# A change to a kernel

A Trainium2 kernel in raw Bass. Each change is traced through the code before it is run; then its result is given, and at the end why.

## The inputs

From the reference program:

~~~python
D_MODEL = 1024
BATCH = 1
SEQ = 512
DEPTH = 1
HGRN_HEADS = 4
HGRN_DK = 128
HGRN_DV = 128
HGRN_WIDTH = HGRN_HEADS * HGRN_DV
HGRN_CHUNK = 64
ATT_HEADS = 8
ATT_DH = 64
ATT_WIDTH = ATT_HEADS * ATT_DH
IDX_HEADS = 8
IDX_DIM = 64
TOPK_MAX = 256
Q_BLOCK = 128
N_BUCKETS = 32
MAX_DISTANCE = 128
MIX_WIDTH = HGRN_WIDTH + ATT_WIDTH
FFN_HIDDEN = -(-8 * D_MODEL // (3 * 256)) * 256
EPS = 1e-6
PROJ_SIZES = (HGRN_HEADS * HGRN_DK,
              HGRN_HEADS * HGRN_DK,
              HGRN_WIDTH,
              HGRN_WIDTH,
              ATT_WIDTH,
              ATT_WIDTH,
              ATT_WIDTH,
              IDX_HEADS * IDX_DIM,
              IDX_DIM,
              IDX_HEADS)
PROJ_TOTAL = sum(PROJ_SIZES)
PROJ_SPLITS = tuple(int(v) for v in np.cumsum(PROJ_SIZES)[:-1])
kernel_name = "hymba_hgrn2_dsa_sandwich_block"
_drawn_inputs = setup_inputs
def setup_inputs(seed: int = 0) -> dict:
    key = jax.random.key(seed)
    ks = jax.random.split(key, 14)
    f32 = jnp.float32
    n = lambda k, shape, s: jax.random.normal(k, shape, f32) * s
    return {
        "x": n(ks[0], (BATCH, SEQ, D_MODEL), 1.0),
        "w_in": n(ks[1], (DEPTH, D_MODEL, PROJ_TOTAL), D_MODEL ** -0.5),
        "lb_logits": n(ks[2], (DEPTH + 1, HGRN_HEADS * HGRN_DK), 0.5),
        "hgrn_gnorm": 1.0 + n(ks[3], (DEPTH, HGRN_DV), 0.1),
        "rel_bias": n(ks[4], (N_BUCKETS, ATT_HEADS), 0.5),
        "w_o": n(ks[5], (DEPTH, MIX_WIDTH, D_MODEL), MIX_WIDTH ** -0.5),
        "norm_pre_mix": 1.0 + n(ks[6], (DEPTH, D_MODEL), 0.1),
        "norm_post_mix": 1.0 + n(ks[7], (DEPTH, D_MODEL), 0.1),
        "norm_pre_ffn": 1.0 + n(ks[8], (DEPTH, D_MODEL), 0.1),
        "norm_post_ffn": 1.0 + n(ks[9], (DEPTH, D_MODEL), 0.1),
        "w_gate": n(ks[10], (DEPTH, D_MODEL, FFN_HIDDEN), D_MODEL ** -0.5),
        "w_up": n(ks[11], (DEPTH, D_MODEL, FFN_HIDDEN), D_MODEL ** -0.5),
        "w_down": n(ks[12], (DEPTH, FFN_HIDDEN, D_MODEL), FFN_HIDDEN ** -0.5),
    }
def setup_inputs(seed=0):
    import zlib
    import numpy as np
    out = dict(_drawn_inputs(seed))
    spreads = {}
    factors = {}
    for name, (base, spread) in spreads.items():
        noise = np.random.default_rng([zlib.crc32(name.encode()), seed]).standard_normal(out[name].shape)
        drawn = base * np.exp(spread * noise) if base else spread * noise
        out[name] = __import__('jax').numpy.asarray(drawn.astype(out[name].dtype))
    for name, factor in factors.items():
        out[name] = (out[name] * factor).astype(out[name].dtype)
    return out
~~~

## The kernel

This version passes the check below. Parts that the changes do not touch are left out, as marked.

~~~python
from contextlib import ExitStack
import numpy as np
import concourse.bass as bass
from concourse import mybir
P = 128
F32 = mybir.dt.float32
F32R = mybir.dt.float32r
U32 = mybir.dt.uint32
ALU = mybir.AluOpType
ACT = mybir.ActivationFunctionType
HEADS_A, DK = 4, 128
HEADS_B, DH = 8, 64
TOPK_MAX = 256
N_BUCKETS, MAX_DISTANCE = 32, 128
EPS = 1e-6
# ... lines 16 to 25 left out
def hymba_layer(nc, x, w_in, lb_logits, hgrn_gnorm, rel_bias, w_o, norm_pre_mix, norm_post_mix,
                norm_pre_ffn, norm_post_ffn, w_gate, w_up, w_down, onehot, out):
    _, S, D = x.shape
    F = w_gate.shape[2]
    TB = S // P
    KT = D // P
    FT = F // P
    W = HEADS_A * DK
    TOP = min(TOPK_MAX, S // 4)
    assert (S, D, W, TB, KT, FT, TOP) == (512, 1024, 512, 4, 8, 22, 128)
    CH = KT * 256
# ... lines 37 to 39 left out
    grow = nc.dram_tensor("bias_row", [HEADS_B, S + P], F32, kind="Internal").ap()
    vscr = nc.dram_tensor("odd_v_rows", [TB // 2, P, W], F32, kind="Internal").ap()
    vmir = nc.dram_tensor("odd_v_rows_mirror", [TB // 2, P, W], F32, kind="Internal").ap()
    gscr = nc.dram_tensor("bias_by_distance", [HEADS_B, P, NEAR + P], F32, kind="Internal").ap()
    SEG = {"f": W, "q": 0, "i": 2 * W, "g": 3 * W, "aq": 4 * W, "ak": 5 * W, "av": 6 * W, "iq": 7 * W}
    chunks = [("iq", 0), ("iq", 1), ("ikw", 0)]
    chunks += [(s, c) for s in ("f", "q", "i", "av", "g", "aq", "ak") for c in range(2)]
    J_WO = len(chunks)
    chunks += [("wo", c) for c in range(KT // 2)]
# ... lines 49 to 51 left out
    J_DN = len(chunks)
    chunks += [("down", c) for c in range(FT // 2)]
    NCH = len(chunks)
    IKW = DH + HEADS_B
    groups = []
    for j in range(J_WO):
        for m in range(1 if chunks[j][0] == "ikw" else 2):
            groups.append((j, chunks[j][0], chunks[j][1], m))
    first_group = {}
    for g, (j, kind, c, m) in enumerate(groups):
        first_group.setdefault(kind, g)
    LEVELS = [1, 2, 4, 8, 16, 32, 64]
    G_L0 = first_group["i"] + 1
    LEVEL_AT = {G_L0 + l: l for l in range(len(LEVELS))}
    G_DIAG = G_L0 - 1
    G_ENDS, G_OFF, G_REC, G_YNORM, G_YTURN, G_YGATE = (G_L0 + len(LEVELS) + n for n in (0, 1, 2, 4, 8, 9))
    PAIRS = [(c, s) for c in range(TB) for s in range(c)]
    AHEAD = 3
    G_TOPK = first_group["f"] + 2
    UNITS = TB * HEADS_B
    DOTS = (TB - 1) * HEADS_B
    TURN_LAG, PV_LAG = 3, 5
    EARLY = HEADS_B - 2
    unit_order = [(b, h) for b in range(TB) for h in range(HEADS_B)]
    unit_order[EARLY:EARLY + 4] = [(1, 0), (1, 1), (0, EARLY), (0, EARLY + 1)]
    TURN_BANK = (4, 6, 4, 2)
    with ExitStack() as ctx:
        def sb(name, shape, dt=F32):
            return ctx.enter_context(nc.sbuf_tensor(name, shape, dt))
        def sem(name):
            return ctx.enter_context(nc.semaphore(name))
        PS = ctx.enter_context(nc.psum_tensor("PS", [P, 8, 512], F32))
        hT_hi = sb("hT_hi", [P, KT, S], F32R)
        hT_lo = sb("hT_lo", [P, KT, S], F32R)
        raw = sb("raw", [P, 2, CH])
# ... lines 87 to 92 left out
        with ExitStack() as low:
            low.enter_context(nc.sbuf_tensor("A1_front", [P, 6144], F32))
            QK = low.enter_context(nc.sbuf_tensor("QK", [P, 3, HEADS_B, S], F32R))
# ... lines 96 to 98 left out
        ff = sb("ff", [P, FT, 2, S], F32R)
# ... lines 100 to 104 left out
        iw = sb("iw", [P, TB, HEADS_B])
        ss = sb("ss", [P, 40])
        ms = sb("ms", [P, 40])
        rstd = sb("rstd", [P, 40])
        mhalf = sb("mhalf", [P, 16])
# ... lines 110 to 114 left out
        far = sb("far", [P, HEADS_B])
# ... lines 116 to 121 left out
        QS, QX, KS = QK[:, 0], QK[:, 1], QK[:, 2]
# ... lines 123 to 140 left out
        x2 = A2[:, 0:4096].rearrange("p (t d) -> p t d", t=TB)
        bT = A2[:, 4096:6144]
        DECAY = {1: bT}
        at = 2048
# ... lines 145 to 148 left out
        oh_sb, tab, g_sb = A2[0:N_BUCKETS, 4096:4736], A2[0:N_BUCKETS, 4736:4744], A2[0:HEADS_B, 4768:5408]
# ... lines 150 to 153 left out
        gain_out = A2[:, 6144:7168]
        raw_ikw = A2[:, 7296:7296 + KT * IKW]
        Bh = A2[:, 0:4096].rearrange("p (h c) -> p h c", h=HEADS_B)
        junk = a1(18432, 1024)
        junk_mid = a1(10240, 1024)
# ... lines 159 to 165 left out
        s_hi_half = sem("first_w_hi_half")
        s_lo_half = sem("first_w_lo_half")
        s_hi = sem("w_hi_ready")
        s_lo = sem("w_lo_ready")
# ... lines 170 to 175 stand in the diff
        s_dve = sem("dve_chain")
        s_const = sem("const_ready")
        s_hx = sem("h_ready")
        s_hps = sem("hT_psum")
# ... lines 180 to 213 left out
        s_o = sem("hgrn_o_psum")
        s_half = sem("half_of_squares")
        s_ya = sem("hgrn_o_sbuf")
        s_yn = sem("hgrn_y_normed")
# ... lines 218 to 223 stand in the diff
        s_ptp = sem("probsT_psum")
        s_pts = [sem("probsT_sbuf_even"), sem("probsT_sbuf_odd")]
        s_pv = sem("pv_done")
        s_yb = sem("attention_y_normed")
# ... lines 228 to 239 left out
        s_dn = sem("down_psum")
# ... lines 241 to 244 left out
        def block_done(i):
# ... lines 246 to 248 left out
            return b if h == HEADS_B - 1 and b < TB - 1 else None
        def qk_bank(i):
            return 6 if i % 3 == 2 and i < EARLY else QK_BANK[i % 3]
        def ended(b):
            return unit_order.index((b, HEADS_B - 1)) + 1
        def indexer_beside(g):
            n = (g - first_group["f"]) * KT - 6
            return range(min(max(n, 0), DOTS), min(max(n + KT, 0), DOTS))
        def level_bank(l, p):
            return 4 + 2 * (l % 2) + p
        def last_of_chunk(g):
            return g + 1 == len(groups) or groups[g + 1][0] != groups[g][0]
        def evacuated(eng, g):
            eng.wait_ge(s_ev[g % 4], g // 4 + 1)
        NORMS = [("in", t) for t in range(TB)] + [("hgrn", 0)]
        for t in range(TB):
            NORMS += [("mix", t), ("ffn", t)]
        NORMS += [("out", t) for t in range(TB)]
        def norm(kind, t):
            return NORMS.index((kind, t)) + 1
# ... lines 269 to 274 left out
        def used(eng, j):
            if j < J_WO:
                eng.wait_ge(s_proj, sum(g[0] <= j for g in groups))
            elif j < J_FF:
                eng.wait_ge(*((s_wo, TB) if j >= J_FF - 2 else (s_rows, j - J_WO + 1)))
            elif j < J_DN:
                eng.wait_ge(s_gu, 2 * (j - J_FF + 1))
            else:
                eng.wait_ge(s_rows, KT // 2 - 2 + j - J_DN + 1)
        def raw_src(j):
# ... lines 285 to 287 left out
            if kind in ("wo", "down"):
                src = wo if kind == "wo" else wd
                return src[c * 2 * P:(c + 1) * 2 * P, :].rearrange("(k p) n -> p k n", p=P)
            if kind in ("i", "av"):
                return wi[c * 4 * P:(c + 1) * 4 * P, SEG[kind]:SEG[kind] + W].rearrange("(k p) n -> p k n", p=P)
            src = {"gate": wg, "up": wu}.get(kind, wi)
            lo = c * 256 + SEG.get(kind, 0)
            return src[:, lo:lo + 256].rearrange("(k p) n -> p k n", p=P)
# ... lines 296 to 298 left out
        def raw_view(j):
            if j == J_IKW:
                return raw_ikw.rearrange("p (k n) -> p k n", k=KT)
            return view(raw[:, ring_of(j) % 2, :], j)
# ... lines 303 to 316 left out
        def w_split(j):
            if w_slot(j) == 2:
                return view(w_x[:, 0, :], j), view(w_x[:, 1, :], j)
            return view(w_hi[:, w_slot(j), :], j), view(w_lo[:, w_slot(j), :], j)
        def view(t, j):
            kind = chunks[j][0]
            if kind == "ikw":
                return t[:, 0:KT * IKW].rearrange("p (k n) -> p k n", k=KT)
            return t.rearrange("p (k n) -> p k n", k={"wo": 2, "down": 2, "i": KT // 2, "av": KT // 2}.get(kind, KT))
# ... lines 326 to 342 left out
        def _(sp):
# ... lines 344 to 347 left out
            for j in range(1, NCH):
                if j == J_IKW:
                    sp.dma_start(raw_view(j), raw_src(j)).then_inc(s_ikw, 16)
                    continue
# ... lines 352 to 354 left out
            for t in range(TB):
                for half in range(2):
                    c = slice(half * 512, (half + 1) * 512)
                    sp.wait_ge(s_fin, 2 * t + half + 1)
                    sp.dma_start(out_d[t * P:(t + 1) * P, c], x2[:, t, c]).then_inc(s_out, 16)
            sp.wait_ge(s_out, 16 * 2 * TB)
        @block.gpsimd
        def _(pool):
            n_chain = [0]
            def link(ins):
# ... lines 365 to 370 stand in the diff
            link(pool.memset(ident[:, :], 0.0))
            pool.affine_select(out=ident[:, :], in_=ident[:, :], compare_op=ALU.not_equal, fill=1.0, base=0,
                               pattern=[[-1, P]], channel_multiplier=1).then_inc(s_const, 1)
            pool.memset(ones_row, 1.0).then_inc(s_ones, 1)
# ... lines 375 to 381 stand in the diff
                    v = lmask[:, l, e, :].rearrange("p (n z) -> p n z", z=z)
                    link(pool.affine_select(out=v, in_=v, compare_op=ALU.is_ge, fill=0.0, base=first,
                                            pattern=[[-2 * z, 64 // z], [0, z]], channel_multiplier=step))
                    link(pool.affine_select(out=v, in_=v, compare_op=ALU.is_ge, fill=0.0, base=z - 1 - first,
                                            pattern=[[2 * z, 64 // z], [0, z]], channel_multiplier=-step))
            link(pool.memset(mirror[:, :], 0.0))
            link(pool.affine_select(out=mirror[:, :], in_=mirror[:, :], compare_op=ALU.not_equal, fill=1.0, base=1 - P,
                                    pattern=[[1, P]], channel_multiplier=1))
            link(pool.memset(M0[:, :], 0.0))
# ... lines 391 to 393 left out
            pool.dma_start(gscr, grow[:, S - NEAR:S + P].unsqueeze(1).to_broadcast([HEADS_B, P, NEAR + P])).then_inc(s_gst, 16)
# ... lines 395 to 402 left out
            for i, z in enumerate(LEVELS):
                halves = DECAY[z].rearrange("p (n u) -> p n u", u=2)
                pool.tensor_tensor(DECAY[2 * z].unsqueeze(2), halves[:, :, 0:1], halves[:, :, 1:2], ALU.mult).then_inc(s_T, 1)
# ... lines 406 to 413 left out
            for h in range(HEADS_B):
# ... lines 415 to 417 left out
            pool.tensor_copy(Bh[:, :, 0:S - NEAR], far[:, :].unsqueeze(2).to_broadcast([P, HEADS_B, S - NEAR])
# ... lines 419 to 421 left out
                pool.dma_start(gain_mid[:, a, :], gain[0, :].partition_broadcast(P)).then_inc(s_mid, 16)
            pool.wait_ge(s_ss, norm("hgrn", 0))
            inv_root(16, 16, DK)
# ... lines 425 to 430 stand in the diff
                b, h = unit_order[u]
                n = (b + 1) * P
                if h == 0 and b:
# ... lines 434 to 439 left out
                pool.tensor_tensor(BM[u % 3][:, 0:n], Bh[:, h, (TB - 1 - b) * P:S], M, ALU.add).then_inc(s_bm, 1)
            pool.wait_ge(s_bm, UNITS)
            for t in range(TB):
# ... lines 443 to 455 stand in the diff
                raw_landed(act, j)
                slot_free(act, j)
                act.activation(w_split(j)[0], raw_view(j), ACT.Copy).then_inc(s_hi, 1)
            def turn_hi(n, banks, t):
                act.wait_ge(s_hps, n + 1)
                act.activation(hT_hi[:, :, t * P:(t + 1) * P],
                               PS[:, banks:banks + 2, :].rearrange("p a (k t) -> p (a k) t", t=P),
                               ACT.Copy).then_inc(s_hhi, 1)
# ... lines 464 to 469 left out
            def square_in(t):
# ... lines 471 to 473 left out
                act.activation(ya[:, 0:D], xin[:, t, :], ACT.Square, accum_out=ss[:, t:t + 1]).then_inc(s_sq, 1)
                act.wait_ge(s_sq, t + 1)
                act.activation(ms[:, t:t + 1], ss[:, t:t + 1], ACT.Copy, scale=1.0 / D, bias=EPS).then_inc(s_ss, 1)
            def split_first(m):
                raw_landed(act, 0)
                cols = slice(m * P, (m + 1) * P)
                act.activation(w_split(0)[0][:, :, cols], raw_view(0)[:, :, cols], ACT.Copy).then_inc(s_hi if m else s_hi_half, 1)
            square_in(0)
            square_in(1)
            turn_hi(0, TURN_BANK[0], 0)
            square_in(2)
            act.wait_ge(s_gps, 1)
            act.activation(g_sb[:, 0:S], PS[0:HEADS_B, 0, :], ACT.Copy)
            act.activation(g_sb[:, S:S + P], PS[0:HEADS_B, 1, 0:P], ACT.Copy).then_inc(s_gsb, 1)
            turn_hi(1, TURN_BANK[1], 1)
# ... lines 489 to 491 left out
            turn_hi(2, TURN_BANK[2], 2)
            turn_hi(3, TURN_BANK[3], 3)
            split(1)
# ... lines 495 to 498 left out
            def evac(g):
# ... lines 500 to 504 left out
                if kind in ("iq", "aq"):
                    if kind == "aq":
                        act.wait_ge(s_o, TB)
                    for e in range(2):
                        scale = DH ** -0.5 if kind == "aq" else 1.0
                        act.activation(QS[0:DH, 2 * h + e, :], ps[e * DH:(e + 1) * DH, :], ACT.Copy, scale=scale)
                        act.activation(QX[DH:P, 2 * h + e, :], ps[e * DH:(e + 1) * DH, :], ACT.Copy,
                                       scale=scale).then_inc(s_sth, 1)
                elif kind == "ak":
                    for e in range(2):
                        act.activation(KS[0:DH, 2 * h + e, :], ps[e * DH:(e + 1) * DH, :], ACT.Copy).then_inc(s_sth, 1)
                elif kind == "ikw":
                    act.wait_ge(s_hx, TB)
                    act.activation(KS[0:DH, 0, :], ps[0:DH, :], ACT.Copy)
                    act.activation(iwT[DH:IKW, :], ps[DH:IKW, :], ACT.Copy).then_inc(s_sth, 2)
                elif kind == "f":
                    if g == first_group["f"]:
# ... lines 522 to 525 left out
                elif kind == "i":
                    if c == 1:
                        even, odd = (first_group["i"] + 2 * m) % 4, (first_group["i"] + 2 * m + 1) % 4
                        act.activation(V[:, 2 * m * W:(2 * m + 1) * W], PS[:, even, :], ACT.Copy).then_inc(s_ev[even], 1)
                        act.activation(Vn[:, m, :], PS[:, odd, :], ACT.Copy).then_inc(s_ev[odd], 1)
                    if (c, m) == (1, 1):
                        for i in range(4):
                            evacuated(act, first_group["i"] + i)
                        act.dma_start(vscr.rearrange("m p n -> p m n"), Vn).then_inc(s_vs, 16)
                else:
                    for t in (2 * m, 2 * m + 1) if c == 1 else ():
                        b = (first_group["av"] + t) % 4
                        act.activation(av[:, t * W:(t + 1) * W], PS[:, b, :], ACT.Copy).then_inc(s_ev[b], 1)
            def level_operands(l):
# ... lines 540 to 543 left out
                act.activation(late(l).rearrange("p (n z) -> p n z", z=z), upper(A, z)[:, :, 1, :], ACT.Copy)
                for e in range(2):
                    o = act.activation(rows_of(early(l), z, e), early_rows(kT, z, e), ACT.Copy)
                o.then_inc(s_Z, 1)
            def y_hi_a(h):
                if h == 0:
                    act.wait_ge(s_yg, TB)
                    used(act, J_WO - 1)
                act.activation(hT_hi[:, h, :], hb(gT, h), ACT.Copy).then_inc(s_yhi, 1)
            def y_hi_b(b):
                act.wait_ge(s_ybt, b + 1)
                act.activation(hT_hi[:, 4:8, b * P:(b + 1) * P],
                               PS[:, 6, :].rearrange("p (k t) -> p k t", t=P), ACT.Copy).then_inc(s_yhi, 1)
            def attend(i):
                if i < UNITS:
# ... lines 559 to 561 left out
                    act.activation(Pb[i % 4][:, 0:n], Pb[i % 4][:, 0:n], ACT.Exp, bias=nm[:, i:i + 1],
                                   accum_out=sm[:, b * HEADS_B + h:b * HEADS_B + h + 1]).then_inc(s_ex, 1)
                if (i - TURN_LAG) % 2 == 0 and TURN_LAG <= i < UNITS + TURN_LAG:
                    turned_to_sbuf(act, i - TURN_LAG, lambda o, p: act.activation(o, p, ACT.Copy))
# ... lines 566 to 570 left out
            for g, (j, kind, c, m) in enumerate(groups):
# ... lines 572 to 576 left out
                    act.activation(rl[u % 2][:, 0:n], PS[:, 4 + u % 2, 0:n], ACT.Relu).then_inc(s_rl, 1)
                if j + 2 == AHEAD and last_of_chunk(g):
                    split(j + 2)
                if g + 1 == len(groups):
# ... lines 581 to 587 stand in the diff
                if g == G_OFF:
                    for i in range(len(PAIRS)):
                        act.wait_ge(s_off, i + 1)
                        act.activation(So[:, i, :], PS[:, 4 + i % 4, :], ACT.Copy).then_inc(s_ofs, 1)
                if g == G_YNORM:
                    act.wait_ge(s_ya, TB)
                    for i in range(16):
                        if i == 8:
                            o.then_inc(s_half, 1)
                            act.wait_ge(s_half, 1)
# ... lines 598 to 603 stand in the diff
            split(J_WO + 1)
# ... lines 605 to 627 stand in the diff
            turn_hi(TB + 2, 4, 2)
            turn_hi(TB + 3, 6, 3)
            for i in range(FT // 2):
                split(J_FF + 2 * i + 2)
# ... lines 632 to 636 left out
                act.wait_ge(s_fr, 2 * i + 1)
                act.activation(ff[:, 2 * i, 0, :], fraw[0], ACT.Copy).then_inc(s_fhi, 1)
                split(J_FF + 2 * i + 3)
                act.wait_ge(s_fr, 2 * i + 2)
# ... lines 641 to 651 stand in the diff
            def link(ins):
                n_chain[0] += 1
                ins.then_inc(s_dve, 1)
                dve.wait_ge(s_dve, n_chain[0])
            def split(j):
                dve.wait_ge(s_hi, j + 1)
                hi, lo = w_split(j)
                dve.tensor_tensor(lo, raw_view(j), hi.bitcast(F32), ALU.subtract).then_inc(s_lo, 1)
            def turn_lo(n, banks, t):
                dve.wait_ge(s_hhi, n + 1)
                dve.tensor_tensor(hT_lo[:, :, t * P:(t + 1) * P],
                                  PS[:, banks:banks + 2, :].rearrange("p a (k t) -> p (a k) t", t=P),
                                  hT_hi[:, :, t * P:(t + 1) * P].bitcast(F32), ALU.subtract).then_inc(s_hlo, 1)
            def scale_in(t):
                dve.wait_ge(s_rs, norm("in", t))
                dve.scalar_tensor_tensor(out=xin[:, t, :], in0=xin[:, t, :], scalar=rstd[:, t:t + 1], in1=gain_in,
                                         op0=ALU.mult, op1=ALU.mult).then_inc(s_hx, 1)
            def split_first(m):
# ... lines 670 to 673 left out
                cols = slice(m * P, (m + 1) * P)
                hi, lo = w_split(0)
# ... lines 676 to 681 left out
            turn_lo(0, TURN_BANK[0], 0)
            scale_in(2)
            turn_lo(1, TURN_BANK[1], 1)
# ... lines 685 to 687 left out
            turn_lo(2, TURN_BANK[2], 2)
            turn_lo(3, TURN_BANK[3], 3)
            dve.wait_ge(s_small, 64)
            link(dve.tensor_tensor(lbw[:, 0, :], lbt[:, 0, :], lbt[:, 1, :], ALU.max))
# ... lines 692 to 694 left out
            split(1)
            dve.wait_ge(s_lbe, 1)
            link(dve.tensor_tensor(lbw[:, 3, :], lbw[:, 1, :], lbw[:, 2, :], ALU.add))
            link(dve.reciprocal(lbw[:, 3, :], lbw[:, 3, :]))
            link(dve.tensor_tensor(lbw[:, 4, :], lbw[:, 1, :], lbw[:, 3, :], ALU.mult))
            link(dve.tensor_scalar(lbw[:, 5, :], lbw[:, 4, :], -1.0, 1.0, ALU.mult, ALU.add))
            def silu_mul(g):
                j, kind, c, m = groups[g]
                n_sig = g - first_group["q"] if kind == "q" else g - first_group["g"] + 4
                dve.wait_ge(s_sig, n_sig + 1)
                dst = hb(qT if kind == "q" else gT, 2 * c + m)
                dve.tensor_tensor(dst, PS[:, g % 4, :], dst, ALU.mult).then_inc(s_ev[g % 4], 1)
            def topk_round(r):
# ... lines 708 to 710 left out
                link(dve.max(top8[:, :], SC[b]))
                link(dve.match_replace(SC[b], top8[:, :], SC[b], TAKEN))
                if k == 15:
                    dve.tensor_scalar(SC[b], SC[b], 0.5 * (FUTURE + TAKEN), CLOSED, ALU.is_gt,
# ... lines 715 to 723 stand in the diff
            def merge(l):
                z = LEVELS[l]
                dve.wait_ge(s_ma, TB + 2 * l)
                for p in range(TB // 2):
# ... lines 728 to 735 left out
            def chunk_ends():
# ... lines 737 to 739 left out
                for h in range(HEADS_A):
                    dve.tensor_scalar(UX[:, h * P:(h + 1) * P], hb(A, h)[:, 3 * P:4 * P], eB[:, h, 2:3], None,
                                      ALU.mult)
                    o = dve.tensor_scalar(LX[:, h * P:(h + 1) * P], hb(kT, h)[:, 0:P], eB[:, h, 1:2], None,
                                          ALU.mult)
# ... lines 745 to 753 left out
            def y_gate():
                for h in range(HEADS_A):
                    evacuated(dve, first_group["g"] + h)
                for t in range(TB):
                    dve.wait_ge(s_yt, t + 1)
                    v = gT.rearrange("p (h t) -> p h t", t=S)[:, :, t * P:(t + 1) * P]
                    dve.scalar_tensor_tensor(out=v, in0=PS[:, 4 + t, :].rearrange("p (h t) -> p h t", t=P),
                                             scalar=gn[:, 0:1], in1=v, op0=ALU.mult, op1=ALU.mult).then_inc(s_yg, 1)
            def stack_lo(g):
# ... lines 763 to 766 left out
                scale = DH ** -0.5 if kind == "aq" else 1.0
                for e in range(1 if kind == "ikw" else 2):
                    dve.wait_ge(s_sth, before + (2 if kind == "ikw" else e + 1))
                    p, i = ps[e * DH:(e + 1) * DH, :], 0 if kind == "ikw" else 2 * h + e
                    if kind in ("iq", "aq"):
                        hi = (QX[DH:P, i, :] if e else QS[0:DH, i, :]).bitcast(F32)
# ... lines 773 to 779 stand in the diff
            def evac(g):
                if g in STACKED:
                    stack_lo(g)
                elif groups[g][1] in ("q", "g"):
                    silu_mul(g)
            def advance(l):
                if l == 0:
                    for h in range(HEADS_A):
                        evacuated(dve, first_group["q"] + h)
                    dve.tensor_tensor(A, qT, bT, ALU.mult).then_inc(s_adv, 1)
# ... lines 790 to 797 left out
                dve.tensor_tensor(late_half, late_half, half_before.to_broadcast([P, 1024 // z, z]), ALU.mult)
                for e in range(2):
# ... lines 800 to 804 left out
                    o = dve.tensor_tensor(early_half, early_half,
                                          half_after.to_broadcast([P, HEADS_A * TB // 2, 64 // z, z]), ALU.mult)
# ... lines 807 to 815 left out
            def y_norm_b(b):
                u = slice(8 * b, 8 * b + 8)
                dve.wait_ge(s_ex, ended(b))
                link(dve.reciprocal(rs[:, u], sm[:, u]))
# ... lines 820 to 822 left out
                dve.tensor_tensor(yb[b % 2].rearrange("p (h d) -> p h d", d=DH),
                                  PS[:, 4 + b % 2, :].rearrange("p (h d) -> p h d", d=DH),
                                  rs[:, u].unsqueeze(2).to_broadcast([P, HEADS_B, DH]), ALU.mult).then_inc(s_yb, 1)
            def attend(i):
                if i < UNITS:
# ... lines 828 to 832 left out
                    link(dve.tensor_tensor_reduce(Pb[i % 4][:, 0:n], PS[:, qk_bank(i), 0:n], BM[i % 3][:, 0:n], 1.0,
                                                  -3.4e38, ALU.add, ALU.max, mx[:, i:i + 1]))
                    dve.tensor_scalar(nm[:, i:i + 1], mx[:, i:i + 1], -1.0, None, ALU.mult).then_inc(s_nm, 1)
# ... lines 836 to 845 left out
            for g, (j, kind, _, m) in enumerate(groups):
# ... lines 847 to 856 left out
                for u in indexer_beside(g):
                    b, h = u // 8 + 1, u % 8
                    n = (b + 1) * P
                    if u == 0:
                        dve.wait_ge(s_iwp, 1)
                        dve.tensor_scalar(iw[:, :, :], PS[:, 6, 0:TB * HEADS_B].rearrange("p (t h) -> p t h", t=TB),
                                          HEADS_B ** -0.5 * DH ** -0.5, None, ALU.mult).then_inc(s_iws, 1)
                        dve.wait_ge(s_iws, 1)
                    dve.wait_ge(s_rl, u + 1)
                    if h == 0:
                        o = dve.tensor_scalar(SC[b], rl[u % 2][:, 0:n], iw[:, b, h:h + 1], None, ALU.mult)
                    else:
                        dve.wait_ge(s_sc, u)
                        o = dve.scalar_tensor_tensor(out=SC[b], in0=rl[u % 2][:, 0:n], scalar=iw[:, b, h:h + 1],
                                                     in1=SC[b], op0=ALU.mult, op1=ALU.add)
                    o.then_inc(s_sc, 1)
                if j + 2 == AHEAD and last_of_chunk(g):
                    split(j + 2)
# ... lines 875 to 881 left out
                if g == first_group["q"] - 1:
                    for h in range(HEADS_A):
                        evacuated(dve, first_group["f"] + h)
                        o = dve.tensor_scalar(hb(bT, h), hb(kT, h), lbw[:, 5, h:h + 1], lbw[:, 4, h:h + 1],
                                              ALU.mult, ALU.add)
                    link(o)
                    for e in range(2):
                        o = dve.tensor_scalar(chunks_of(kT, e), in_row_order(bT, e), -1.0, 1.0, ALU.mult, ALU.add)
                    o.then_inc(s_f, 1)
                if g == G_REC:
# ... lines 892 to 901 stand in the diff
            y_lo_b(TB - 1)
            split(J_WO + 1)
            split(J_WO + 2)
            split(J_WO + 3)
            split(J_WO + 4)
            dve.wait_ge(s_mid, 16 * 6)
            def add_mix(k):
                dve.wait_ge(s_ss, norm("mix", k))
                link(dve.tensor_tensor(scr[k], PS[:, 2 * k:2 * k + 2, :].rearrange("p a n -> p (a n)"),
                                       gain_mid[:, 0, :], ALU.mult))
                dve.wait_ge(s_rs, norm("mix", k))
                dve.scalar_tensor_tensor(out=x2[:, k, :], in0=scr[k], scalar=rstd[:, 4 + k:5 + k],
                                         in1=x2[:, k, :], op0=ALU.mult, op1=ALU.add).then_inc(s_x2, 1)
            def norm_x2(k):
                dve.wait_ge(s_rs, norm("ffn", k))
                dve.wait_ge(s_x2, k + 1)
                dve.scalar_tensor_tensor(out=scr[k], in0=x2[:, k, :], scalar=rstd[:, 8 + k:9 + k],
                                         in1=gain_mid[:, 1, :], op0=ALU.mult, op1=ALU.mult).then_inc(s_hx, 1)
            add_mix(0)
            norm_x2(0)
            add_mix(1)
# ... lines 923 to 930 stand in the diff
            turn_lo(TB + 2, 4, 2)
            turn_lo(TB + 3, 6, 3)
            def ff_mul(f):
                dve.wait_ge(s_fs, f + 1)
                link(dve.tensor_tensor(sig[f % 2], PS[:, f % 2, :], sig[f % 2], ALU.mult))
# ... lines 936 to 938 left out
                dve.tensor_tensor(fraw[f % 2], PS[:, 2 + f % 2, :], sig[f % 2], ALU.mult).then_inc(s_fr, 1)
            def ff_lo(f):
                dve.wait_ge(s_fhi, f + 1)
                dve.tensor_tensor(ff[:, f, 1, :], fraw[f % 2], ff[:, f, 0, :].bitcast(F32),
                                  ALU.subtract).then_inc(s_flo, 1)
            for i in range(FT // 2):
                split(J_FF + 2 * i + 2)
# ... lines 946 to 948 left out
                split(J_FF + 2 * i + 3)
                ff_lo(2 * i + 1)
            for j in range(J_DN + 2, NCH):
# ... lines 952 to 960 stand in the diff
                    dve.scalar_tensor_tensor(out=x2[:, t, c], in0=o[:, c], scalar=rstd[:, 12 + t:13 + t],
                                             in1=x2[:, t, c], op0=ALU.mult, op1=ALU.add).then_inc(s_fin, 1)
        @block.tensor
        def _(pe):
            def passes(k, lhs, rhs, out, first, last):
                for n, (a, b) in enumerate(((0, 1), (1, 0), (0, 0))):
                    o = pe.matmul(out, lhs[a], rhs[b], start=(first and n == 0), stop=(last and n == 2))
                return o
            def feature_group(w, m, M, bank, lo, hi, done, beside=None):
                for k in range(KT):
                    o = passes(k, [x[:, k, m * M:(m + 1) * M] for x in w],
                               [hT[:, k, lo:hi] for hT in (hT_hi, hT_lo)], PS[0:M, bank, lo:hi],
                               k == 0, k == KT - 1)
                    if k == KT - 1 and done is not None:
# ... lines 975 to 977 left out
            def beside(g):
                if len(indexer_beside(g)):
                    return lambda k: indexer_dot(g, k)
                if g + 1 == len(groups):
                    return lambda k: attend(k + EARLY - KT) if k >= KT - EARLY else None
                return None
            def project(g):
                j, kind, c, m = groups[g]
                pe.wait_ge(s_lo, j + 1)
                w = w_split(j)
                if kind in ("i", "av"):
                    for t in (2 * m, 2 * m + 1):
                        first = first_group[kind] + t
                        if c == 0:
                            evacuated(pe, first - 4)
                        for k in range(KT // 2):
                            o = passes(k, [hT[:, KT // 2 * c + k, t * P:(t + 1) * P] for hT in (hT_hi, hT_lo)],
                                       [x[:, k, :] for x in w], PS[:, first % 4, :],
                                       c == 0 and k == 0, c == 1 and k == KT // 2 - 1)
                    o.then_inc(s_proj, 1)
                else:
                    if g >= 4:
                        evacuated(pe, g - 4)
                    feature_group(w, m, IKW if kind == "ikw" else P, g % 4, 0, S, s_proj,
                                  beside(g))
            def turn(src, bank):
                for k in range(KT):
                    o = pe.transpose(PS[:, bank + k // 4, (k % 4) * P:(k % 4 + 1) * P],
                                     src[:, k * P:(k + 1) * P], ident[:, :])
                o.then_inc(s_hps, 1)
            def stacked_dots(out, b, h, kh):
                pe.matmul(out, QS[:, h, b * P:(b + 1) * P], KS[:, kh, 0:(b + 1) * P], start=True, stop=False)
                return pe.matmul(out, QX[:, h, b * P:(b + 1) * P], KS[:, kh, 0:(b + 1) * P], start=False, stop=True)
            def indexer_dot(g, k):
                u = (g - first_group["f"]) * KT + k - 6
                if u == 0:
                    evacuated(pe, first_group["ikw"])
                    for t in range(TB):
                        o = pe.transpose(PS[:, 6, t * HEADS_B:(t + 1) * HEADS_B], iwT[DH:IKW, t * P:(t + 1) * P],
                                         ident[DH:IKW, DH:IKW])
# ... lines 1018 to 1033 left out
            def diagonals():
                pe.wait_ge(s_iws, 1)
                for h in range(HEADS_A):
                    evacuated(pe, first_group["q"] + h)
# ... lines 1038 to 1054 left out
            def recurrence_out():
                pe.wait_ge(s_ofs, len(PAIRS))
                pe.wait_ge(s_ma, 2 * len(LEVELS) + TB)
                for g in range(4):
                    evacuated(pe, first_group["i"] + g)
# ... lines 1060 to 1067 left out
            def turn_y():
                pe.wait_ge(s_yn, 1)
# ... lines 1070 to 1082 left out
            for half in range(2):
                o = pe.matmul(PS[:, 2 + half, :], ones_row, gain_row[:, half * 512:(half + 1) * 512], start=True, stop=True)
# ... lines 1085 to 1089 left out
            pe.matmul(PS[0:HEADS_B, 0, :], tab, oh_sb[:, 0:S], start=True, stop=True)
            pe.matmul(PS[0:HEADS_B, 1, 0:P], tab, oh_sb[:, S:S + P], start=True, stop=True).then_inc(s_gps, 1)
# ... lines 1092 to 1099 left out
            feature_group(w_split(0), 0, P, 0, 0, S // 2, None)
            turn_in(3)
            pe.wait_ge(s_lo, 1)
            feature_group(w_split(0), 1, P, 1, 0, S // 2, None)
            pe.wait_ge(s_hlo, TB)
            for m in range(2):
                feature_group(w_split(0), m, P, m, S // 2, S, s_proj)
# ... lines 1107 to 1113 left out
            def attend(i):
                if i < UNITS:
                    b, h = unit_order[i]
                    if i == 0:
                        pe.wait_ge(s_yg, TB)
# ... lines 1119 to 1124 stand in the diff
                        evacuated(pe, len(groups) - 1)
                    if i >= 3:
                        pe.wait_ge(s_nm, i - 2)
                    stacked_dots(PS[:, qk_bank(i), 0:(b + 1) * P], b, h, h).then_inc(s_qk, 1)
                if i >= PV_LAG:
# ... lines 1130 to 1132 left out
                    if u == 0:
                        for g in range(first_group["av"], first_group["av"] + 4):
                            evacuated(pe, g)
                    if h == 0 and b >= 2:
                        pe.wait_ge(s_yb, b - 1)
                    for s in range(b + 1):
                        o = pe.matmul(PS[:, 4 + b % 2, h * DH:(h + 1) * DH], PT[u % 2][:, s * P:(s + 1) * P],
                                      av[:, s * W + h * DH:s * W + (h + 1) * DH], start=(s == 0), stop=(s == b))
                    o.then_inc(s_pv, 1)
                if TURN_LAG <= i < UNITS + TURN_LAG:
                    u = i - TURN_LAG
                    if u < 2:
                        evacuated(pe, len(groups) - 3 + u)
# ... lines 1146 to 1155 left out
            for g in range(2, len(groups)):
# ... lines 1157 to 1162 left out
                    between_chunks()
                elif g == G_REC:
                    recurrence_out()
                elif g == G_YTURN:
# ... lines 1167 to 1175 stand in the diff
                                   [x[:, kk, half * 512:(half + 1) * 512] for x in w],
                                   PS[:, 2 * t + half, :], first and kk == 0, last and kk == 1)
                return o
            pe.wait_ge(s_ylo, HEADS_A)
            def y_parts(k):
                return hT_hi[:, k, :], hT_lo[:, k, :]
            for c in range(KT // 2 - 2):
                pe.wait_ge(s_lo, J_WO + c + 1)
                for t in range(TB):
# ... lines 1185 to 1191 left out
                    elif c == 0 and t == 3:
                        pe.wait_ge(s_ylo, HEADS_A + TB)
                    o = row_block(J_WO + c, 2 * c, y_parts, t, c == 0, False)
                o.then_inc(s_rows, 1)
# ... lines 1196 to 1205 stand in the diff
                    turn(scr[0], 0)
            pe.wait_ge(s_hlo, TB + 2)
            pe.wait_ge(s_lo, J_FF + 1)
            for m in range(2):
                feature_group(w_split(J_FF), m, P, m, 0, S // 2, None)
# ... lines 1211 to 1213 left out
            for m in range(2):
# ... lines 1215 to 1217 left out
                feature_group(w_split(J_FF + 1), m, P, 2 + m, 0, S // 2, None)
            pe.wait_ge(s_hlo, 2 * TB)
            for j in range(J_FF, J_DN):
                c, up = divmod(j - J_FF, 2)
                pe.wait_ge(s_lo, j + 1)
                for m in range(2):
                    if c >= 1:
                        pe.wait_ge(s_fr, 2 * (c - 1) + m + 1)
                    feature_group(w_split(j), m, P, 2 * up + m, S // 2 if c == 0 else 0, S, s_gu)
            for c in range(FT // 2):
                pe.wait_ge(s_lo, J_DN + c + 1)
                pe.wait_ge(s_flo, 2 * c + 2)
                last = c == FT // 2 - 1
# ... lines 1231 to 1237 stand in the diff
                    o.then_inc(s_rows, 1)
    return nc
_INS = ['x', 'w_in', 'lb_logits', 'hgrn_gnorm', 'rel_bias', 'w_o', 'norm_pre_mix', 'norm_post_mix',
        'norm_pre_ffn', 'norm_post_ffn', 'w_gate', 'w_up', 'w_down']
# ... lines 1242 to 1264 left out
~~~

## The check

Each version is built for the chip and then run in the instruction-level simulator with its race detector on. The run must end, and the outputs must be finite and agree with the reference within bounds. A version can fail by a data race, a semaphore race, a deadlock, NaN or inf, wrong values, a read of memory that it has not written, or a refusal by the build. The simulator fills memory that was never written with NaN and refuses most reads of bytes that still belong to an earlier tile. The race detector takes semaphore waits and drains, with what follows from them, as order. Queue order serves between TensorE's matmuls and transposes, except in the row-tile case below; on another engine it does not order a compute instruction's write after an earlier compute instruction's read, whatever the distance. It also counts as data races, when nothing orders them, two engines on one PSUM bank and 32-partition quadrant, reads included; two matmuls from different row tiles of one tiling mode into one bank and quadrant; and two Pool instructions in which different Q7 cores both read or both write the same 16 partitions, the cores being counted from each operand's start partition. A wait on an engine's compute instruction covers its earlier compute instructions. Most reads of SBUF or PSUM bytes last written under another tensor's name are refused, padding included.

## Change 1, to the kernel above

~~~diff
--- before.py
+++ after.py
@@ -170,6 +170,8 @@
         STACKED = [g for g in range(len(groups)) if groups[g][1] in ("iq", "ikw", "aq", "ak")]
         s_rows = sem("row_chunk_used")
         s_sq = sem("square_of_input")
+        s_sqm = sem("square_of_row_block")
+        s_sqh = sem("square_of_last_half")
         s_ss = sem("sumsq_ready")
         s_rs = sem("rstd_ready")
         s_pool = sem("pool_chain")
@@ -218,6 +220,7 @@
         s_yt = sem("hgrn_yT_psum")
         s_yg = sem("hgrn_yT_gated")
         s_bm = sem("bias_mask")
+        s_qx = sem("query_lo_copied")
         s_qk = sem("logits_psum")
         s_nm = sem("neg_max")
         s_ex = sem("exp_done")
@@ -365,6 +368,8 @@
                 n_chain[0] += 1
                 ins.then_inc(s_pool, 1)
                 pool.wait_ge(s_pool, n_chain[0])
+            def inv_of(col):
+                pool.tensor_tensor(rstd[:, col:col + 1], ms[:, col:col + 1], mhalf[:, 0:1], ALU.pow).then_inc(s_rs, 1)
             def inv_root(col, n, width):
                 link(pool.tensor_scalar(ms[:, col:col + n], ss[:, col:col + n], 1.0 / width, EPS, ALU.mult, ALU.add))
                 pool.tensor_tensor(rstd[:, col:col + n], ms[:, col:col + n], mhalf[:, 0:n], ALU.pow).then_inc(s_rs, 1)
@@ -375,7 +380,7 @@
             link(pool.memset(mhalf[:, :], -0.5))
             for t in range(TB):
                 pool.wait_ge(s_ss, norm("in", t))
-                pool.tensor_tensor(rstd[:, t:t + 1], ms[:, t:t + 1], mhalf[:, 0:1], ALU.pow).then_inc(s_rs, 1)
+                inv_of(t)
             link(pool.memset(lmask[:, :, :, :], 1.0))
             for l, z in enumerate(LEVELS):
                 for e, (first, step) in enumerate(((0, 1), (P - 1, -1))):
@@ -425,6 +430,11 @@
             pool.wait_ge(s_rs, norm("hgrn", 0))
             v = ya.rearrange("p (n d) -> p n d", d=DK)
             pool.tensor_tensor(v, v, rstd[:, 16:32].unsqueeze(2).to_broadcast([P, 16, DK]), ALU.mult).then_inc(s_yn, 1)
+            pool.wait_ge(s_yn, 1)
+            for h in range(HEADS_B):
+                evacuated(pool, first_group["aq"] + h // 2)
+                pool.tensor_copy(QX[0:DH, h, :], QS[DH:P, h, :].bitcast(F32)).then_inc(s_qx, 1)
+                pool.wait_ge(s_qx, h + 1)
             pool.wait_ge(s_bh, 16 * HEADS_B)
             pool.wait_ge(s_bfar, 1)
             for u in range(UNITS):
@@ -443,13 +453,13 @@
                 pool.dma_start(x2[:, t, :], x_d[t * P:(t + 1) * P, :]).then_inc(s_mid, 16)
             for k in range(TB):
                 pool.wait_ge(s_ss, norm("mix", k))
-                inv_root(4 + k, 1, D)
+                inv_of(4 + k)
                 pool.wait_ge(s_ss, norm("ffn", k))
-                inv_root(8 + k, 1, D)
+                inv_of(8 + k)
             pool.dma_start(gain_out, norm_post_ffn[0, :].partition_broadcast(P)).then_inc(s_go, 16)
             for t in range(TB):
                 pool.wait_ge(s_ss, norm("out", t))
-                inv_root(12 + t, 1, D)
+                inv_of(12 + t)
         @block.scalar
         def _(act):
             def split(j):
@@ -581,7 +591,7 @@
                     for i in range(EARLY):
                         attend(i)
                 evac(g)
-                if last_of_chunk(g) and j + 2 <= J_WO and j + 2 != AHEAD:
+                if last_of_chunk(g) and j + 2 < J_WO and j + 2 != AHEAD:
                     split(j + 2)
                 if g + 1 in LEVEL_AT:
                     level_operands(LEVEL_AT[g + 1])
@@ -598,6 +608,7 @@
                         o = act.activation(junk[:, i % 8 * DK:(i % 8 + 1) * DK], ya[:, i * DK:(i + 1) * DK],
                                            ACT.Square, accum_out=ss[:, 16 + i:17 + i])
                     o.then_inc(s_ss, 1)
+            split(J_WO)
             for i in range(EARLY, UNITS + PV_LAG):
                 attend(i)
             y_hi_b(TB - 1)
@@ -605,23 +616,28 @@
             split(J_WO + 2)
             split(J_WO + 3)
             split(J_WO + 4)
+            n_squares = [0]
+            def mean_square(out, src, col):
+                if n_squares[0]:
+                    act.wait_ge(s_sqm, n_squares[0])
+                act.activation(out, src, ACT.Square, accum_out=ss[:, col:col + 1]).then_inc(s_sqm, 1)
+                n_squares[0] += 1
+                act.wait_ge(s_sqm, n_squares[0])
+                act.activation(ms[:, col:col + 1], ss[:, col:col + 1], ACT.Copy, scale=1.0 / D, bias=EPS).then_inc(s_ss, 1)
             def square_mix(k):
                 act.wait_ge(s_wo, k + 1)
-                act.wait_ge(s_ss, norm("mix", k) - 1)
-                act.activation(junk_mid, PS[:, 2 * k:2 * k + 2, :].rearrange("p a n -> p (a n)"),
-                               ACT.Square, accum_out=ss[:, 4 + k:5 + k]).then_inc(s_ss, 1)
+                mean_square(junk_mid, PS[:, 2 * k:2 * k + 2, :].rearrange("p a n -> p (a n)"), 4 + k)
             def square_x2(k):
                 act.wait_ge(s_x2, k + 1)
-                act.wait_ge(s_ss, norm("ffn", k) - 1)
-                act.activation(junk_mid, x2[:, k, :], ACT.Square, accum_out=ss[:, 8 + k:9 + k]).then_inc(s_ss, 1)
+                mean_square(junk_mid, x2[:, k, :], 8 + k)
             square_mix(0)
             square_x2(0)
             square_mix(1)
             square_x2(1)
             square_mix(2)
             turn_hi(TB, 0, 0)
+            turn_hi(TB + 1, 2, 1)
             square_x2(2)
-            turn_hi(TB + 1, 2, 1)
             square_mix(3)
             split(J_FF + 1)
             square_x2(3)
@@ -641,11 +657,20 @@
                 act.activation(ff[:, 2 * i + 1, 0, :], fraw[1], ACT.Copy).then_inc(s_fhi, 1)
             for j in range(J_DN + 2, NCH):
                 split(j)
-            for t in range(TB):
+            for t in range(TB - 1):
                 act.wait_ge(s_dn, t + 1)
-                act.wait_ge(s_ss, norm("out", t) - 1)
-                act.activation(raw[:, t % 2, 0:D], PS[:, 2 * t:2 * t + 2, :].rearrange("p a n -> p (a n)"),
-                               ACT.Square, accum_out=ss[:, 12 + t:13 + t]).then_inc(s_ss, 1)
+                mean_square(raw[:, t % 2, 0:D], PS[:, 2 * t:2 * t + 2, :].rearrange("p a n -> p (a n)"), 12 + t)
+            t = TB - 1
+            for half in range(2):
+                act.wait_ge(s_dn, t + half + 1)
+                act.activation(raw[:, t % 2, half * 512:(half + 1) * 512], PS[:, 2 * t + half, :], ACT.Square,
+                               accum_out=ss[:, 32 + half:33 + half]).then_inc(s_sqh, 1)
+                act.wait_ge(s_sqh, 2 * half + 1)
+                if half == 0:
+                    act.activation(ms[:, 32:33], ss[:, 32:33], ACT.Copy, scale=1.0 / D, bias=EPS).then_inc(s_sqh, 1)
+                else:
+                    act.activation(ms[:, 12 + t:13 + t], ss[:, 33:34], ACT.Identity, scale=1.0 / D,
+                                   bias=ms[:, 32:33]).then_inc(s_ss, 1)
         @block.vector
         def _(dve):
             n_chain = [0]
@@ -715,9 +740,9 @@
                                       ALU.mult).then_inc(s_mask, 1)
             rounds = iter(range(48))
             def topk_share(g):
-                if g < G_L0 - 4:
+                if g < G_L0 - 1:
                     return (1, 2) if last_of_chunk(g) else (2, 1)
-                return (0, 1) if G_REC < g < first_group["ak"] else (1, 1)
+                return (1, 1)
             def topk_rounds(n):
                 for _, r in zip(range(n), rounds):
                     topk_round(r)
@@ -773,7 +798,7 @@
                         outs = (QS[DH:P, i, :], QX[0:DH, i, :])
                     else:
                         hi, outs = KS[0:DH, i, :].bitcast(F32), (KS[DH:P, i, :],)
-                    for t in outs:
+                    for t in outs[:1] if kind == "aq" else outs:
                         o = dve.scalar_tensor_tensor(out=t, in0=p, scalar=scale, in1=hi, op0=ALU.mult,
                                                      op1=ALU.subtract)
                 o.then_inc(s_ev[g % 4], 1)
@@ -892,10 +917,11 @@
                     for c in range(TB):
                         dve.wait_ge(s_o, c + 1)
                         dve.tensor_copy(ya[:, c * W:(c + 1) * W], PS[:, 4 + c, :]).then_inc(s_ya, 1)
-                if last_of_chunk(g) and j + 2 <= J_WO and j + 2 != AHEAD:
+                if last_of_chunk(g) and j + 2 < J_WO and j + 2 != AHEAD:
                     split(j + 2)
                 if g >= G_TOPK:
                     topk_rounds(topk_share(g)[1])
+            split(J_WO)
             for i in range(EARLY, UNITS + PV_LAG):
                 attend(i)
             y_norm_b(TB - 1)
@@ -923,8 +949,8 @@
             norm_x2(1)
             add_mix(2)
             turn_lo(TB, 0, 0)
+            turn_lo(TB + 1, 2, 1)
             norm_x2(2)
-            turn_lo(TB + 1, 2, 1)
             add_mix(3)
             split(J_FF + 1)
             norm_x2(3)
@@ -952,9 +978,16 @@
                 split(j)
             dve.wait_ge(s_go, 16)
             for t in range(TB):
-                dve.wait_ge(s_ss, norm("out", t))
                 o = raw[:, t % 2, D:2 * D]
-                link(dve.tensor_tensor(o, PS[:, 2 * t:2 * t + 2, :].rearrange("p a n -> p (a n)"), gain_out, ALU.mult))
+                if t < TB - 1:
+                    dve.wait_ge(s_ss, norm("out", t))
+                    link(dve.tensor_tensor(o, PS[:, 2 * t:2 * t + 2, :].rearrange("p a n -> p (a n)"), gain_out,
+                                           ALU.mult))
+                else:
+                    for half in range(2):
+                        c = slice(half * 512, (half + 1) * 512)
+                        dve.wait_ge(s_sqh, 2 * half + 1)
+                        link(dve.tensor_tensor(o[:, c], PS[:, 2 * t + half, :], gain_out[:, c], ALU.mult))
                 dve.wait_ge(s_rs, norm("out", t))
                 for half in range(2):
                     c = slice(half * 512, (half + 1) * 512)
@@ -1119,6 +1152,7 @@
                     if b == 0:
                         evacuated(pe, first_group["aq"] + h // 2)
                         evacuated(pe, first_group["ak"] + h // 2)
+                        pe.wait_ge(s_qx, h + 1)
                     if i == 1:
                         evacuated(pe, len(groups) - 4)
                     elif i == EARLY + 2:
@@ -1167,9 +1201,9 @@
                     turn_y()
             for i in range(EARLY, UNITS + PV_LAG):
                 attend(i)
-            def row_block(j, k0, acts, t, first, last):
+            def row_block(j, k0, acts, t, first, last, kks=(0, 1)):
                 w = w_split(j)
-                for kk in range(2):
+                for kk in kks:
                     k = k0 + kk
                     for half in range(2):
                         o = passes(k, [x[:, t * P:(t + 1) * P] for x in acts(k)],
@@ -1196,10 +1230,13 @@
             pe.wait_ge(s_lo, J_FF)
             for t in range(TB):
                 for c in (KT // 2 - 2, KT // 2 - 1):
-                    if t == 3 and c == KT // 2 - 1:
+                    if t == 3 and c == KT // 2 - 2:
+                        row_block(J_WO + c, 2 * c, y_parts, t, False, False, (0,))
                         pe.wait_ge(s_hx, TB + 2)
                         turn(scr[1], 2)
-                    o = row_block(J_WO + c, 2 * c, y_parts, t, False, c == KT // 2 - 1)
+                        row_block(J_WO + c, 2 * c, y_parts, t, False, False, (1,))
+                    else:
+                        o = row_block(J_WO + c, 2 * c, y_parts, t, False, c == KT // 2 - 1)
                 o.then_inc(s_wo, 1)
                 if t == 2:
                     pe.wait_ge(s_hx, TB + 1)
@@ -1231,7 +1268,18 @@
                 for t in (2, 3, 0, 1) if c == 0 else range(TB):
                     if c == 0 and t == 0:
                         pe.wait_ge(s_fr, FT)
-                    o = row_block(J_DN + c, 2 * c, lambda k: (ff[:, k, 0, :], ff[:, k, 1, :]), t, c == 0, last)
+                    def acts(k):
+                        return ff[:, k, 0, :], ff[:, k, 1, :]
+                    if last and t == TB - 1:
+                        w = w_split(J_DN + c)
+                        for half in range(2):
+                            for kk in range(2):
+                                o = passes(kk, [x[:, t * P:(t + 1) * P] for x in acts(2 * c + kk)],
+                                           [x[:, kk, half * 512:(half + 1) * 512] for x in w],
+                                           PS[:, 2 * t + half, :], False, kk == 1)
+                            o.then_inc(s_dn, 1)
+                        continue
+                    o = row_block(J_DN + c, 2 * c, acts, t, c == 0, last)
                     if last:
                         o.then_inc(s_dn, 1)
                 if not last:
~~~

### Trace

1. The diff, hunk by hunk.
- New semaphores `s_sqm`, `s_sqh`, `s_qx`.
- Pool: `inv_of(col)` computes `rstd` from `ms` by `pow` alone; it is used for the "in", "mix", "ffn" and "out" norms.
- Pool: after the `s_yn` multiply, eight copies `QX[0:DH, h, :]` <- `QS[DH:P, h, :]`, each incrementing `s_qx`.
- ACT and DVE: `split(J_WO)` moves from the group loop to just after it.
- ACT: `mean_square` (Square, wait on `s_sqm`, Copy into `ms`, increment `s_ss`); `turn_hi(TB + 1, 2, 1)` moves before `square_x2(2)`.
- ACT: the last output block is squared per half (banks 6, 7; `ss[:, 32:34]`, `ms[:, 32]`, `ms[:, 15]`; `s_dn`, `s_sqh`).
- DVE: `topk_share` changes; `stack_lo` drops the `QX[0:DH]` write for "aq"; `turn_lo(TB + 1, 2, 1)` moves before `norm_x2(2)`; the last block is multiplied per half behind `s_sqh`.
- PE: a wait on `s_qx`; `row_block` gains `kks`; `turn(scr[1], 2)` moves earlier; the last down block increments `s_dn` twice.

2. Group numbers. "iq" 0-3, "ikw" 4, "f" 5-8, "q" 9-12, "i" 13-16, "av" 17-20, "g" 21-24, "aq" 25-28, "ak" 29-32. `J_WO` = 17, `G_L0` = 14, `G_REC` = 23, `G_YNORM` = 25, `G_YTURN` = 29, `G_TOPK` = 7.

3. Norms. `ms` columns 4-15 are now written by ACT before each `s_ss` increment, and Pool waits for `s_ss` before `inv_of`. `s_ss` still gets one increment per norm: 4 + 1 + 8 + 4 = 17. Consecutive squares into `junk_mid` are ordered by the `s_sqm` waits. The dropped wait `s_ss >= norm("mix", 0) - 1` ordered the first square after the hgrn squares. PE's `turn_y` waits `s_yn`, which follows `s_ss` = 5, and `s_wo` comes later on PE, so that order survives. A DVE wait on `s_ss` covers the earlier Square.

4. The Pool copy, legality. It has the same dtype pair as `raw_view(j)` into `w_split`, and both operands are in SBUF. The input starts at partition 64 and the output at 0, 64 partitions each. The Trainium skill does not say whether a Pool copy may shift partitions this way, so the build remains an open point.

5. The Pool copy, cores. The Trainium skill's "GPSIMD Engine Reference" warns that consecutive Pool instructions form no barrier between cores. Counted from each start partition, core 0 reads partitions 64-79 and writes 0-15. `pool.wait_ge(s_yn, 1)` precedes the first copy and `pool.wait_ge(s_qx, h + 1)` follows each one, so every neighbour is ordered. The source for h = 0, 1 is written by `stack_lo(25)`, covered by `evacuated(pool, 25)`; h = 7 needs group 28. Earlier indexer reads of `QX` on PE end before the projection that `s_sth` follows. PE reads head h only after `s_qx >= h + 1`; in `unit_order`, (1, 0) and (1, 1) come after (0, 0) and (0, 1). The values equal the dropped DVE write.

6. Can the copies deadlock? They need DVE's group 28 evacuation. ACT's "aq" evacuation waits `s_o` and `s_proj`, neither of which needs `s_qx` or `s_bm`. PE first waits on `s_qx` inside group 32, so no cycle forms here.

7. `split(J_WO)` after the loop. On both engines it comes before `attend(EARLY)`, and PE needs `s_lo >= 18` only after attention. Counts on `s_hi` and `s_lo` keep their order. `slot_free` is left out.

8. Top-k rounds. Before: groups 7, 8, 9 give 3 each (9); groups 10-23 give 2 each (28, total 37); groups 24-28 give 1 each (42); groups 29-31 reach 48. After: groups 7-12 give 18, and 2 each from group 13 reaches 48 at group 27. All 48 rounds still run. Rounds for b = 2 start at round 16 (group 12 after its evacuation), when the indexer units up to 23 were issued at group 8; b = 3 starts near group 19. The first lines of `topk_round` are left out.

9. The turn reorder. PE order: t = 2 blocks, `s_wo` = 3, wait `s_hx >= 5`, `turn(scr[0], 0)`, t = 3 with kk = 0 into banks 6-7, wait `s_hx >= 6`, `turn(scr[1], 2)`. `s_hx` = 6 comes from `norm_x2(1)`, after `add_mix(1)` read banks 2-3. ACT: `square_mix(2)`, `turn_hi(TB)` needs `s_hps` = 5, `turn_hi(TB + 1)` needs 6; neither needs `square_x2(2)`. DVE's `add_mix(2)` needs `s_rs` for mix 2, and Pool gives that after ffn 1, which ACT has already done. No cycle forms.

10. Does `turn_hi(TB + 1, 2, 1)` overwrite `hT_hi` under a matmul? It writes columns 128:256, while the t = 3 matmuls that now follow the turn read columns 384:512. The t = 1 reads precede the transposes that raise `s_hps`. The transposes clear written-bits of banks 2-3 only, and t = 3 accumulates in banks 6-7. `o` for `s_wo` comes from c = 3, the last matmul. This hunk holds.

11. The last block on PE. `s_dn` reaches 4 after bank 6 and 5 after bank 7. ACT waits for 4, then 5. Each half ends with `stop` at kk = 1.

12. `s_sqh`, run by hand on ACT. Half 0: the Square gives 1, ACT waits for 1, the Copy into `ms[:, 32:33]` gives 2. Half 1: wait `s_dn >= 5`, the Square gives 3, ACT waits for 3, then Identity reads `ss[:, 33:34]` and `ms[:, 32:33]`. Value 3 needs both increments, so the bias read is ordered. Can different increments meet a wait? Between the Copy and the second Square there is only a wait on PE, but both come from one strict FIFO queue, and nobody waits for 2. Value 1 can only come from the first Square. The waits are unambiguous.

13. DVE's last block. `o` = `raw[:, 1, 1024:2048]`, and ACT writes `raw[:, 1, 0:1024]`, disjoint bytes. Bank 6 is read after `s_sqh >= 1`, when ACT's bank 6 read is complete and PE writes only bank 7. Bank 7 is read after 3. The Trainium skill's "PSUM — Partial Sum Buffer" forbids two engines on one bank and quadrant, and these waits keep them apart. The write to `o` at t = 3 follows the t = 1 reads, whose increments go to `s_fin`; the `link` at t = 2 waits on a later DVE instruction and covers them. ACT's write of `raw[:, 1, 0:512]` follows the t = 1 square through `s_sqm`.

14. Columns 32-33. `ss` and `ms` have 40 columns; hgrn uses 16-31. The result is ss33/D + ss32/D + EPS, the full mean square.

15. Weighing. No printed line yields a race, a cycle or a wrong value. The riskiest new access is the partition-shifting Pool copy into `QX[0:DH, h, :]`; its order is closed by `evacuated(pool, first_group["aq"] + h // 2)` and `pe.wait_ge(s_qx, h + 1)`, while its legality stays unsettled. The left-out `slot_free` is a second risk. The forecast is a pass.

Verdict before the run: it passes the check (chance of passing: 66 in 100).

### Result

The version passed the check. It also gave the right result on a Trainium2 chip.

## Why change 1 passed

A near version failed with a data race:

~~~text
RaceCondition: Serialization hazard (Pool instruction with Q7 core 4 reading SBUF partitions 64-79 then Pool instruction with Q7 core 0 reading SBUF partitions 64-79): the earlier instruction is Pool instruction #74 and engine Pool is only synchronized with Pool instructions through #73 when the current instruction issues; two Q7 cores both reading, or both writing, the same 16 SBUF partitions at the same time can corrupt data and hang the Pool engine (seen on trn2 hardware). Make the Pool engine wait for the earlier instruction's completion before it issues the current one.
Earlier instruction:
[cut]
~~~

From that version to this one:

~~~diff
--- before.py
+++ after.py
@@ -431,7 +431,9 @@
             v = ya.rearrange("p (n d) -> p n d", d=DK)
             pool.tensor_tensor(v, v, rstd[:, 16:32].unsqueeze(2).to_broadcast([P, 16, DK]), ALU.mult).then_inc(s_yn, 1)
+            pool.wait_ge(s_yn, 1)
             for h in range(HEADS_B):
                 evacuated(pool, first_group["aq"] + h // 2)
                 pool.tensor_copy(QX[0:DH, h, :], QS[DH:P, h, :].bitcast(F32)).then_inc(s_qx, 1)
+                pool.wait_ge(s_qx, h + 1)
             pool.wait_ge(s_bh, 16 * HEADS_B)
             pool.wait_ge(s_bfar, 1)
~~~

The weakest place was the new Pool loop that copies `QS[DH:P, h, :]` into `QX[0:DH, h, :]`. The message states the rule: two Q7 cores both reading, or both writing, the same 16 SBUF partitions at once can corrupt data and hang Pool, so the later instruction must wait for the earlier one's completion. Cores are counted from each operand's start partition.

The multiply `pool.tensor_tensor(v, v, ...)` on `ya` starts at partition 0, so core 4 reads partitions 64-79. The copy's input starts at `DH` = 64, so core 0 reads those same partitions. The message names this pattern, core 4 then core 0; the earlier instruction is cut, but the numbers identify it. `pool.wait_ge(s_rs, norm("hgrn", 0))` synchronizes Pool through the `pow` (#73), and the multiply is the only Pool instruction between that wait and the first copy, so it is #74. In the near version the only wait between them was `evacuated(pool, ...)`, on another engine's increment. `pool.wait_ge(s_yn, 1)` closes the pair.

`pool.wait_ge(s_qx, h + 1)` closes the mirror case, since the full-width `BM` add that follows reads 64-79 with core 4; no run lacking only that wait is shown. The Trainium skill's "GPSIMD Engine Reference" agrees that consecutive Pool instructions are no barrier between cores.

The data order is separate: `evacuated` covers the write of `QS[DH:P]`, and `pe.wait_ge(s_qx, h + 1)` precedes the matmuls that read `QX`. The change also gave the right result on a Trainium2 chip.

The trace in hindsight. Step 5 decided it: it counted cores from the start partition and named both Pool waits. Step 15 closed the copy by its data waits and omitted these two.

Step 8's "near group 19" is loose by one: by its own count group 19 runs rounds 30 and 31, so round 32, the first for b = 3, falls in group 20.

Step 4 guessed: "the same dtype pair as `raw_view(j)` into `w_split`" rests on the left-out declarations of `w_hi` and `w_lo`, and that copy runs on ACT. The result settles its doubt: the partition-shifting Pool copy builds and was right on the chip. Steps 7 and 8 rested on the left-out `slot_free` and the head of `topk_round`, step 6 partly on left-out waits; the pass settles them for this run. Step 8's counts recompute: 9, 37, 42, 48 at group 31; then 18, and 48 at group 27.

To carry over. When a Pool instruction is added whose operand starts at a partition other than 0, count its Q7 cores from that start and check that a wait on completion separates it from the Pool instruction before it and the one after it. A wait on another engine's semaphore does not do this unless the earlier Pool instruction's completion follows from the waits that engine had passed before its increment.
